# A change to a kernel

A Trainium2 kernel in Tile. Each change is traced through the code before it is run; then its result is given, and at the end why.

## The inputs

From the reference program:

~~~python
D_MODEL = 1024
BATCH = 1
SEQ = 2048
DEPTH = 1
D_MIX = 2 * D_MODEL
A_HEADS = 16
A_HEAD_DIM = 64
A_WIDTH = A_HEADS * A_HEAD_DIM
A_ROT_DIM = A_HEAD_DIM // 4
DILATED_PATTERNS = ((128, 1), (512, 4), (2048, 16))
MLA_HEADS = 8
MLA_Q_RANK = 256
MLA_KV_RANK = 128
MLA_NOPE_DIM = 64
MLA_ROPE_DIM = 32
MLA_V_DIM = 64
MLA_WIDTH = MLA_HEADS * MLA_V_DIM
N_MEM = 256
MEM_HEADS = 4
MEM_HEAD_DIM = 128
MEM_WIDTH = MEM_HEADS * MEM_HEAD_DIM
ROPE_THETA = 500000.0
Q_BLOCK = 128
NORM_EPS = 1e-5
NEG_INF = -1e30
DEEPNORM_ALPHA = (2 * DEPTH) ** 0.25
DEEPNORM_BETA = (8 * DEPTH) ** -0.25
IN_SPLITS = (A_WIDTH, A_WIDTH, A_WIDTH, A_WIDTH,
             MLA_Q_RANK, MLA_KV_RANK, MLA_ROPE_DIM, MLA_WIDTH,
             MEM_WIDTH, MEM_WIDTH)
D_IN = sum(IN_SPLITS)
kernel_name = "hymba_dilated_mla_memory_deepnorm"
_first_inputs = setup_inputs
_narrow_inputs = setup_inputs
~~~

The reference program's inputs, by name, type and shape:

~~~text
x: float32 [1, 2048, 1024]
mem: float32 [1, 256, 1024]
positions: int32 [1, 2048]
g_emb: float32 [1024]
b_emb: float32 [1024]
w_in: float32 [1, 1024, 6048]
g_cq: float32 [1, 256]
g_ckv: float32 [1, 128]
w_uq: float32 [1, 256, 768]
w_ukv: float32 [1, 128, 1024]
w_mem_kv: float32 [1, 1024, 1024]
g_out_a: float32 [1, 1024]
g_out_b: float32 [1, 512]
g_out_m: float32 [1, 512]
w_out: float32 [1, 2048, 1024]
g_post: float32 [1, 1024]
b_post: float32 [1, 1024]
~~~

## The kernel

This version passes the check below. Parts that the changes do not touch are left out, as marked.

~~~python
import math
from collections import deque
from contextlib import ExitStack
import concourse.bass as bass
import concourse.tile as tile
from concourse import mybir
from concourse.masks import make_identity
from concourse._compat import with_exitstack
F32 = mybir.dt.float32
F32R = mybir.dt.float32r
F16 = mybir.dt.float16
BF16 = mybir.dt.bfloat16
I32 = mybir.dt.int32
# ... lines 14 to 18 left out
S, D, P = 2048, 1024, 128
NT, NCH, NQ = S // P, D // P, S // 512
AH, AE = 16, 64
BH, BR = 8, 32
MH = 4
EPS = 1e-5
# ... lines 25 to 36 left out
def two_pi_parts():
    import numpy as np
    parts, rest = [], 2.0 * math.pi
    for bits in (8, 8, 8):
# ... lines 41 to 43 left out
        parts.append(v)
        rest -= v
    parts.append(float(np.float32(rest)))
    return parts
@with_exitstack
def tile_layer(ctx: ExitStack, tc: tile.TileContext, x, mem, pos, invf, sgn, g_embT, b_embT, g_emb, b_emb, w_in,
# ... lines 50 to 55 left out
        for kind, (bufs, width) in kinds.items():
# ... lines 57 to 69 left out
    def scratch(name, shape, dt=F32):
        return dram.tile(shape, dt, name=name)
    qh_n = scratch("qh_n", [AH, AE, S])
    q_r = scratch("q_r", [AH, 2 * AE, S])
    k_n = scratch("k_n", [AH, 2 * AE, S + WRAP])
    kh_r = scratch("kh_r", [AH, AE, S])
    mraw = scratch("mraw", [AH, 48, P])
    mneg = scratch("mneg", [AH, S])
    va_d = scratch("va_d", [AH // 2, S + WRAP, 258], F16)
    un_a = scratch("un_a", [1, AH * AE], BF16)
    oa_d = scratch("oa_d", [3, S, AH * 65])
# ... lines 81 to 96 left out
    h_d = scratch("h_d", [S, D])
# ... lines 98 to 105 left out
    nc.vector.memset(eps_t, EPS)
# ... lines 107 to 110 left out
    def rsqrt(pool, dst, var, tag, bufs=2):
        shp = list(var.shape)
        sd = pool.tile(shp, F32, tag=tag + "a", bufs=bufs, name="rs_sd")
        nc.scalar.activation(sd, var, AF.Sqrt, bias=eps_t, scale=1.0)
        y0 = pool.tile(shp, F32, tag=tag + "b", bufs=bufs, name="rs_y0")
        nc.vector.reciprocal(y0, sd)
        t0 = pool.tile(shp, F32, tag=tag + "a", bufs=bufs, name="rs_t0")
        nc.vector.tensor_tensor(out=t0, in0=y0, in1=y0, op=ALU.mult)
        t1 = pool.tile(shp, F32, tag=tag + "c", bufs=bufs, name="rs_t1")
        nc.vector.scalar_tensor_tensor(out=t1, in0=var, scalar=EPS, in1=t0, op0=ALU.add, op1=ALU.mult)
        t2 = pool.tile(shp, F32, tag=tag + "a", bufs=bufs, name="rs_t2")
        nc.vector.tensor_scalar(out=t2, in0=t1, scalar1=-0.5, scalar2=1.5, op0=ALU.mult, op1=ALU.add)
        nc.vector.tensor_tensor(out=dst, in0=y0, in1=t2, op=ALU.mult)
    def mm3(ps, chunks, between=None):
        n = 3 * len(chunks)
        i = 0
        for sh, sl, mh, ml in chunks:
            if between is not None:
                between()
            for a, b in ((sh, mh), (sh, ml), (sl, mh)):
                nc.tensor.matmul(ps, R(a), R(b), start=(i == 0), stop=(i == n - 1))
                i += 1
    fill = deque()
    def step():
        if fill:
            f = fill.popleft()
# ... lines 137 to 141 left out
    def drain():
        while fill:
            step()
    def paced(idle, rate):
        calls = [0]
        def between():
            calls[0] += 1
            k = calls[0] - idle
            if k > 0:
                for _ in range(int(k * rate) - int((k - 1) * rate)):
# ... lines 152 to 158 left out
    def split_weights(pool, src, n, tag="w", raws=1):
# ... lines 160 to 164 left out
        nc.gpsimd.tensor_tensor(out=R(wl[:]), in0=raw, in1=wh, op=ALU.subtract)
        return wh, wl
    def value_block(vpool, chunks, vnat, unscale_row, dst, vt_bufs=1, both=False):
# ... lines 168 to 177 left out
        nc.vector.tensor_scalar(out=am[:, 0:1].bitcast(I32), in0=am[:, 1:2].bitcast(I32), scalar1=0x7F800000,
                                scalar2=None, op0=ALU.bitwise_and)
        nc.vector.tensor_scalar(out=am[:, 2:3], in0=am[:, 0:1], scalar1=2.0 ** -13, scalar2=None, op0=ALU.mult)
# ... lines 181 to 186 left out
        for n in range(NQ):
            c = slice(n * 512, (n + 1) * 512)
            nc.scalar.activation(vh[:, c], vt[:, c], AF.Copy, scale=am[:, 3:4])
            nc.vector.scalar_tensor_tensor(out=vl[:, c], in0=vt[:, c], scalar=am[:, 3:4], in1=vh[:, c],
                                           op0=ALU.mult, op1=ALU.subtract)
        def turn(half, src, o):
            def go():
# ... lines 194 to 202 left out
                if half == 1 and o and dst is not None:
                    dst_t = dst.rearrange("(t p) c -> p t c", p=P)
# ... lines 205 to 210 left out
    with ExitStack() as p1:
# ... lines 212 to 223 left out
        def norm_in(p0, g):
            ts = slice(2 * g, 2 * g + 2)
            xs, mvs = [], p0.tile([P, 2, 2], F32, tag="mv", bufs=2, name="mv")
            for i in range(2):
                t = 2 * g + i
                xt = p0.tile([P, D], F32, tag="xt", bufs=6, name="xt")
                nc.sync.dma_start(out=xt, in_=x[t * P:(t + 1) * P, :])
                layer_stats(p0, xt, mvs[:, i, :])
                xs.append(xt)
            nc.vector.tensor_copy(stats[:, 0, ts], mvs[:, :, 0])
            rsqrt(p0, stats[:, 1, ts], mvs[:, :, 1], "rs")
            for i in range(2):
                t = 2 * g + i
                nc.vector.tensor_scalar(out=xs[i], in0=xs[i], scalar1=stats[:, 0, t:t + 1], scalar2=stats[:, 1, t:t + 1],
                                        op0=ALU.subtract, op1=ALU.mult)
            n, half = g // 2, slice(256 * (g % 2), 256 * (g % 2) + 256)
            for c in range(0, NCH, 2):
# ... lines 241 to 249 left out
                nc.gpsimd.tensor_tensor(out=R(hl[n][:, c:c + 2, half]), in0=hf, in1=hh[n][:, c:c + 2, half], op=ALU.subtract)
        def weights(b):
            wh, wl = split_weights(wpool, w_in[b], D)
# ... lines 253 to 259 left out
        class Sink:
# ... lines 261 to 267 left out
            def take(self, src, n):
# ... lines 269 to 274 left out
                if self.is_q:
                    lr = self.lr[:].rearrange("p (r j) -> p r j", r=16)[:, :, n * 32:(n + 1) * 32]
                    nc.vector.tensor_tensor(out=R(lr), in0=to_r(src), in1=to_r(hi[:]), op=ALU.subtract)
                else:
                    lo = sk.tile([P, 512], F32, tag="st_l", name="st_l")
                    nc.vector.tensor_tensor(out=R(lo[:]), in0=src, in1=hi, op=ALU.subtract)
# ... lines 281 to 288 left out
        def tables():
            with tc.tile_pool(name="tg", bufs=1, reuse_waits="tile", side="right") as p0:
                pi32 = p0.tile([P, 384], I32, name="pi32")
# ... lines 292 to 295 left out
                pf = p0.tile([P, 384], F32, name="pf")
                nc.vector.tensor_copy(pf, pi32)
                ang = p0.tile([P, 384], F32, name="ang")
                nc.vector.tensor_scalar(out=ang[:, 0:128], in0=pf[:, 0:128], scalar1=fq[:, 0:1], scalar2=None, op0=ALU.mult)
                nc.vector.tensor_scalar(out=ang[:, 128:384], in0=pf[:, 128:384], scalar1=fq[:, 1:2], scalar2=None, op0=ALU.mult)
                for which, turn in ((0, 0.25), (1, 0.0)):
                    k0 = p0.tile([P, 384], F32, tag="tk", bufs=2, name="k0")
                    nc.vector.tensor_scalar(out=k0, in0=ang, scalar1=1.0 / (2.0 * math.pi), scalar2=turn, op0=ALU.mult, op1=ALU.add)
                    k1 = p0.tile([P, 384], F32, tag="tk", bufs=2, name="k1")
                    nc.vector.tensor_scalar(out=k1, in0=k0, scalar1=MAGIC, scalar2=None, op0=ALU.add)
                    k2 = p0.tile([P, 384], F32, tag="tk", bufs=2, name="k2")
                    nc.vector.tensor_scalar(out=k2, in0=k1, scalar1=-MAGIC, scalar2=None, op0=ALU.add)
                    r = ang
                    for i, c in enumerate(two_pi_parts()):
                        r2 = p0.tile([P, 384], F32, tag="tr", bufs=2, name="r2")
                        nc.vector.scalar_tensor_tensor(out=r2, in0=k2, scalar=-c, in1=r, op0=ALU.mult, op1=ALU.add)
                        r = r2
                    r3 = p0.tile([P, 384], F32, tag="tr", bufs=2, name="r3")
                    nc.vector.tensor_scalar(out=r3, in0=r, scalar1=math.pi * 2 * turn, scalar2=None, op0=ALU.add)
# ... lines 315 to 326 left out
        def rotary(is_q):
# ... lines 328 to 330 left out
            for n in range(NQ):
                tb = []
                for which in range(2):
                    t = ro.tile([P, 512], F32, tag=f"trg{which}", name="trg")
                    nc.sync.dma_start(out=t, in_=AP(trig_d[which], n * 512, [[0, 16], [S, 8], [1, 512]]))
                    tb.append(t)
# ... lines 337 to 339 left out
                for first, other, op, sink in ((pa, pb, ALU.subtract, sa), (pb, pa, ALU.add, sb)):
                    t1 = ro.tile([P, 512], F32, tag="rp1", name="rp1")
                    nc.vector.tensor_tensor(out=t1, in0=first, in1=cos, op=ALU.mult)
                    t2 = ro.tile([P, 512], F32, tag="rp2", name="rp2")
                    nc.vector.tensor_tensor(out=t2, in0=other, in1=sin, op=ALU.mult)
# ... lines 345 to 348 left out
        with tc.tile_pool(name="sk", bufs=2, reuse_waits="tile", side="right") as sk:
            with tc.tile_pool(name="p0", bufs=1, side="right") as p0:
# ... lines 351 to 366 left out
            with tc.tile_pool(name="ro", bufs=1, reuse_waits="tile", side="right") as ro:
                rotary(False)
                with tc.tile_pool(name="sl", bufs=2, reuse_waits="tile", side="right") as sl:
# ... lines 370 to 372 left out
        def gate_chunk(g, w, n, between):
# ... lines 374 to 376 left out
            nc.vector.tensor_scalar(out=sg, in0=sg, scalar1=gO[:, g:g + 1], scalar2=None, op0=ALU.mult)
# ... lines 378 to 382 left out
        with tc.tile_pool(name="va", bufs=2, reuse_waits="tile", side="right") as va:
# ... lines 384 to 386 left out
            ge, be = row(va, g_emb, D, "ge"), row(va, b_emb, D, "be")
            def natural(t):
                ht = va.tile([P, D], F32, tag="hn", bufs=2, name="hn")
                nc.sync.dma_start(out=ht, in_=x[t * P:(t + 1) * P, :])
                nc.vector.tensor_scalar(out=ht, in0=ht, scalar1=stats[:, 0, t:t + 1], scalar2=stats[:, 1, t:t + 1],
                                        op0=ALU.subtract, op1=ALU.mult)
                nc.gpsimd.tensor_tensor(out=ht, in0=ht, in1=ge, op=ALU.mult)
                nc.gpsimd.tensor_tensor(out=ht, in0=ht, in1=be, op=ALU.add)
                nc.sync.dma_start(out=h_d[t * P:(t + 1) * P, :], in_=ht)
            for b in range(8):
# ... lines 397 to 400 left out
                fill.extend([None] * 12 + [z for t in turns for z in (t, None)])
            gate_block(0, step)
            drain()
        with tc.tile_pool(name="gm", bufs=2, reuse_waits="tile", side="right") as gm:
            def window_mask(shape, coef, base_lo, base_hi, name):
                m = gm.tile([P, 256], BF16, bufs=1, name=name)
                n = shape[0] * shape[1]
                v = m[:, 0:n].rearrange("p (a b) -> p a b", a=shape[0])
                nc.gpsimd.memset(m, 0.0)
                nc.gpsimd.affine_select(out=v, in_=v, pattern=[[coef[0], shape[0]], [coef[1], shape[1]]], base=base_lo,
                                        channel_multiplier=-1, compare_op=ALU.is_ge, fill=NEG)
                nc.gpsimd.affine_select(out=v, in_=v, pattern=[[-coef[0], shape[0]], [-coef[1], shape[1]]], base=base_hi,
# ... lines 413 to 417 left out
            def maxima(pair):
# ... lines 419 to 423 left out
                for e in range(2):
# ... lines 425 to 427 left out
                    for t in range(16):
                        a, b = max(0, 8 * t - 4), min(128, 8 * t + 12)
                        z = a - (8 * t - 4)
                        jobs.append((q[:, t * P:(t + 1) * P], kr[:, :, a:b], wm1[:, :, z:z + b - a]))
# ... lines 432 to 464 left out
        def memory_kv(p0):
# ... lines 466 to 480 left out
            def finish(b, ps):
                t = p0.tile([P, 2, 256], F32, tag="mkv", bufs=2, name="mkv")
                if b < MH:
                    nc.scalar.copy(R(t[:, 0, :]), ps[:, 0:256])
                    nc.vector.tensor_tensor(out=R(t[:, 1, :]), in0=ps[:, 0:256], in1=t[:, 0, :], op=ALU.subtract)
                    nc.sync.dma_start(out=mkv_d[b], in_=t)
                    return
                vt = p0.tile([P, 256], F32, tag="mvt", bufs=2, name="mvt")
                nc.scalar.copy(vt, ps[:, 0:256])
                def turn():
                    pt = ps_x()
                    for i in range(2):
                        nc.tensor.transpose(pt[:, i * P:(i + 1) * P], vt[:, i * P:(i + 1) * P], ident)
                    pv = pt[:, 0:256].rearrange("p (k e) -> p k e", k=2)
                    nc.scalar.copy(R(t[:, :, 0:P]), pv)
                    nc.vector.tensor_tensor(out=R(t[:, :, P:2 * P]), in0=pv, in1=t[:, :, 0:P], op=ALU.subtract)
                    nc.sync.dma_start(out=mkv_d[b], in_=t)
                fill.insert(2, turn)
            def block(b):
                got = {}
# ... lines 501 to 518 left out
            for i, (_, parts) in enumerate(blocks):
                if i + 2 < len(blocks):
                    weigh, last = blocks[i + 2][0], parts[3]
# ... lines 522 to 524 left out
        with tc.tile_pool(name="pm", bufs=2, reuse_waits="tile", side="right") as pm:
# ... lines 526 to 529 left out
            for h in range(AH):
                ph = slice(8 * h, 8 * h + 8)
                nc.sync.dma_start(out=m1[ph, :], in_=AP(mraw[h], 0, [[256, 8], [1, 256]]))
                nc.sync.dma_start(out=m2[ph, :].rearrange("p (c u) -> p c u", c=4), in_=AP(mraw[h], 16 * P, [[64, 8], [512, 4], [1, 64]]))
                nc.sync.dma_start(out=m3[ph, :].rearrange("p (r j) -> p r j", r=16), in_=AP(mraw[h], 32 * P, [[16, 8], [128, 16], [1, 16]]))
# ... lines 535 to 541 left out
            nc.vector.tensor_scalar(out=R(mx3[:]), in0=mx2, scalar1=-1.0, scalar2=None, op0=ALU.mult)
            for h in range(AH):
# ... lines 544 to 547 left out
        with tc.tile_pool(name="ma", bufs=2, reuse_waits="tile", side="right") as ma:
            scale = P ** -0.5
            def memory_chunk(h, n, kk, mv, qh, ql):
# ... lines 551 to 555 left out
                def scores(i):
                    qs = slice(i * P, (i + 1) * P)
                    sc = ps_x()
                    mm3(sc[:, 0:256], [(qh[:, qs], ql[:, qs], kk[:, 0, :], kk[:, 1, :])])
                    nm = ma.tile([P, 2], F32, tag="mnm", bufs=4, name="mnm")
                    nc.vector.tensor_reduce(out=nm[:, 0:1], in_=sc[:, 0:256], axis=AX.X, op=ALU.max)
                    nc.vector.tensor_scalar(out=nm[:, 1:2], in0=nm[:, 0:1], scalar1=-scale, scalar2=None, op0=ALU.mult)
                    pr = ma.tile([P, 256], F32, tag="mpr", bufs=4, name="mpr")
                    den = ma.tile([P, 1], F32, tag="mdn", bufs=4, name="mdn")
                    nc.scalar.activation(pr, sc[:, 0:256], AF.Exp, bias=nm[:, 1:2], scale=scale, accum_out=den)
                    nc.vector.reciprocal(rd[:, i:i + 1], den)
                    prs[i] = pr
                def turn(i):
# ... lines 569 to 574 left out
                    nc.vector.tensor_tensor(out=R(ptl[:, :, qs]), in0=pv, in1=pth[:, :, qs], op=ALU.subtract)
                def values(i):
# ... lines 577 to 583 left out
                    nc.vector.scalar_tensor_tensor(out=om[:, i, :], in0=po[:, 0:128], scalar=rd[:, i:i + 1], in1=t,
                                                   op0=ALU.mult, op1=ALU.add)
# ... lines 586 to 589 left out
                S_, T_, V_ = ([at(f, i) for i in range(4)] for f in (scores, turn, values))
# ... lines 591 to 595 left out
            for h in range(MH):
# ... lines 597 to 601 left out
                for n in range(NQ):
# ... lines 603 to 606 left out
                    nc.vector.tensor_tensor(out=R(ql[:]), in0=ps, in1=qh, op=ALU.subtract)
                    fill.extend(memory_chunk(h, n, kk, mv, qh, ql))
            fill.extend(late)
            drain()
        with tc.tile_pool(name="cl", bufs=2, reuse_waits="tile", side="right") as cl:
# ... lines 612 to 617 left out
            for blocks, width, gain, dst in (((0, 1), 256, gq, (cqh_d, cql_d)), ((2,), 128, gk, (ckh_d, ckl_d))):
                ws = [weights(B_C + b) for b in blocks]
                def norm(n, raw, sqs, blocks=blocks, width=width, gain=gain, dst=dst):
# ... lines 621 to 624 left out
                    var = cl.tile([P, 512], F32, tag="var", bufs=1, name="var")
                    nc.vector.tensor_scalar(out=var, in0=pss, scalar1=1.0 / width, scalar2=None, op0=ALU.mult)
                    rs = cl.tile([P, 512], F32, tag="rs", bufs=1, name="rs")
                    rsqrt(cl, rs, var, "rq", 1)
                    for i in range(len(blocks)):
                        cn = cl.tile([P, 512], F32, tag="cn", bufs=1, name="cn")
                        nc.vector.scalar_tensor_tensor(out=cn, in0=raw[i], scalar=gain[:, i:i + 1], in1=rs, op0=ALU.mult, op1=ALU.mult)
# ... lines 632 to 634 left out
                        nc.gpsimd.tensor_tensor(out=R(lo[:]), in0=cn, in1=ch, op=ALU.subtract)
                        for d, t in zip(dst, (ch, lo)):
                            nc.sync.dma_start(out=(d[i] if len(blocks) > 1 else d[:])[:, c], in_=t)
                for n in range(NQ):
                    raw, sqs = [], []
                    for i, w in enumerate(ws):
# ... lines 641 to 645 left out
                        raw.append(cr)
                        sqs.append(sq)
                    fill.extend([None] * 3 + [lambda n=n, raw=raw, sqs=sqs, norm=norm: norm(n, raw, sqs)])
# ... lines 649 to 651 left out
            def bounds():
# ... lines 653 to 658 left out
                nc.vector.tensor_scalar(out=am[:, 2, :].bitcast(I32), in0=am[:, 1, :].bitcast(I32), scalar1=0x7F800000,
                                        scalar2=None, op0=ALU.bitwise_and)
                nc.vector.tensor_scalar(out=vscale[:, 0, :], in0=am[:, 2, :], scalar1=2.0 ** -13, scalar2=None, op0=ALU.mult)
# ... lines 662 to 666 left out
            fill.append(bounds)
            drain()
        with tc.tile_pool(name="kr", bufs=2, reuse_waits="tile", side="right") as cl:
# ... lines 670 to 672 left out
            for n in range(NQ):
                c = slice(n * 512, (n + 1) * 512)
                tb = []
                for which in range(2):
                    t = cl.tile([64, 512], F32, tag=f"kt{which}", bufs=1, name="kt")
                    nc.sync.dma_start(out=t, in_=AP(trig_d[which], 8 * S + n * 512, [[0, 4], [S, 16], [1, 512]]))
                    tb.append(t)
                ps = project(w, n, step)
                t1 = cl.tile([32, 512], F32, tag="k1", bufs=1, name="k1")
                nc.vector.tensor_tensor(out=t1, in0=ps[0:32, :], in1=tb[0][0:32, :], op=ALU.mult)
                t2 = cl.tile([32, 512], F32, tag="k2", bufs=1, name="k2")
                nc.vector.scalar_tensor_tensor(out=t2, in0=ps[32:64, :], scalar=sg[32:64, :], in1=tb[1][32:64, :], op0=ALU.mult, op1=ALU.mult)
                t3 = cl.tile([32, 512], F32, tag="k3", bufs=1, name="k3")
                nc.vector.tensor_tensor(out=t3, in0=t1, in1=t2, op=ALU.add)
# ... lines 687 to 689 left out
                nc.vector.tensor_tensor(out=R(kl[:]), in0=t3, in1=kh, op=ALU.subtract)
# ... lines 691 to 718 left out
        if True:
            with tc.tile_pool(name="up", bufs=2, side="right", reuse_waits="tile") as up:
                def all_weights(src, n, blocks, name):
                    hi = up.tile([P, blocks, n], F32, bufs=1, name=name + "h")
                    lo = up.tile([P, blocks, n], F32, bufs=1, name=name + "l")
                    for b in range(blocks):
# ... lines 725 to 727 left out
                        nc.gpsimd.tensor_tensor(out=R(lo[:, b, :]), in0=raw[:, 0:n], in1=hi[:, b, :], op=ALU.subtract)
# ... lines 729 to 734 left out
                def split_store(src, dh, dl, engine):
# ... lines 736 to 738 left out
                    engine.tensor_tensor(out=R(lo[:]), in0=src, in1=h, op=ALU.subtract)
                    nc.sync.dma_start(out=dh, in_=h)
                    nc.sync.dma_start(out=dl, in_=lo)
                def up_chunk(n):
# ... lines 743 to 769 left out
                    def rope(which):
# ... lines 771 to 774 left out
                        for first, other, op, r0 in ((pa, pb, ALU.subtract, 64), (pb, pa, ALU.add, 80)):
                            t1 = up.tile([P, 512], F32, tag="u1", bufs=1, name="u1")
                            nc.vector.tensor_tensor(out=t1, in0=first, in1=tb[:, 0, :], op=ALU.mult)
                            t2 = up.tile([P, 512], F32, tag="ul", name="u2")
                            nc.vector.tensor_tensor(out=t2, in0=other, in1=tb[:, 1, :], op=ALU.mult)
                            nc.gpsimd.tensor_tensor(out=t1, in0=t1, in1=t2, op=op)
                            split_store(t1[:], mqh_d[:, r0:r0 + 16, c], mql_d[:, r0:r0 + 16, c], nc.gpsimd)
                    def values(b):
# ... lines 783 to 786 left out
                        nc.vector.scalar_tensor_tensor(out=vl, in0=ps, scalar=vscale[:, 1, b:b + 1], in1=vh, op0=ALU.mult, op1=ALU.subtract)
# ... lines 788 to 800 left out
                    q, k, v, t = ([at(f, b) for b in range(4)] for f in (queries, keys, values, turn))
                    return [load] + [None] * 4 + [q[0], None, q[1], q[2], None, q[3], at(rope, 0), at(rope, 1), v[0], k[0], t[0],
                                                  v[1], k[1], t[1], v[2], k[2], t[2], v[3], k[3], t[3]]
                for n in range(NQ):
                    fill.extend(up_chunk(n))
                fill.popleft()()
# ... lines 807 to 820 left out
                    vsets[0] = value_set(vs0.enter_context(tc.tile_pool(name="vs0", bufs=1, side="right")))
                    vals0 = load_values(0)
                    ones_rows(sets[0])
                    for i in range(8):
                        repeat_parts(0, i)
    W2 = 1024
    def probabilities(pool, ps, scale, lo_engine, hi_engine=None, bufs=(4, 6), pair=None):
        pf = pool.tile([P, W2], F32, tag="pf", bufs=bufs[0], name="pf")
        nc.scalar.activation(pf, ps, AF.Exp, bias=shift_t, scale=scale)
        ph, pl = pair or [pool.tile([P, W2], F16, tag=tag, bufs=bufs[1], name=tag) for tag in ("ph", "pl")]
        if hi_engine is None:
            nc.scalar.activation(ph, ps, AF.Exp, bias=shift_t, scale=scale)
        else:
            hi_engine.tensor_copy(ph, pf)
        lo_engine.tensor_tensor(out=pl, in0=pf, in1=ph, op=ALU.subtract)
        return ph, pl
    def attend(po, items):
        n = len(items)
        for i, (ph, pl, v) in enumerate(items):
            nc.tensor.matmul(po[:, 0:65], ph, v[:, 0:65], start=(i == 0), stop=False, skip_group_check=True)
            nc.tensor.matmul(po[:, 0:64], ph, v[:, 65:129], start=False, stop=False, skip_group_check=True)
            nc.tensor.matmul(po[:, 0:65], pl, v[:, 0:65], start=False, stop=(i == n - 1), skip_group_check=True)
    class Pipeline:
        AHEAD = 3
        def __init__(self):
            self.wait = deque()
        def push(self, scores, values):
            finish = scores()
            if len(self.wait) == self.AHEAD:
                self.pop()
            self.wait.append((values, finish()))
        def pop(self):
            values, got = self.wait.popleft()
            values(got)
    pipe = Pipeline()
    def cut(pp, i):
        return pp[0][:, P * i:P * i + P], pp[1][:, P * i:P * i + P]
    hq = ctx.enter_context(tc.tile_pool(name="hq", bufs=1))
    class Head:
        def __init__(self, h):
            self.qh, self.ql, self.kl, self.kh = msets[h % 2]
            nc.gpsimd.memset(self.kh[96:97, :], 1.0)
            nc.sync.dma_start(out=self.qh[0:96, :], in_=mqh_d[h])
            nc.sync.dma_start(out=self.kh[0:64, :], in_=mkh_d[h])
# ... lines 865 to 891 left out
    lv = []
    def load_lv(pair):
        nc.sync.dma_start(out=lv[pair % 2][:].rearrange("p (t c) -> p t c", c=258), in_=vb_d[pair].rearrange("(t p) c -> p t c", p=P))
    def latent_units(h):
        def begin():
# ... lines 897 to 900 left out
            if h == 2:
                for t, src in rows4:
                    nc.sync.dma_start(out=t, in_=AP(src, 0, [[0, P], [1, t.shape[1]]]))
        vp = lv[h // 2 % 2][:].rearrange("p (t h c) -> p t h c", h=2, c=129)
        cur = heads[h]
        e = h % 2
        acc = {}
        def unit(n, k2):
            c = slice(n * 512, (n + 1) * 512)
            early = h == n == 0 and k2 < 2
            def scores():
                ps = bank("s")
                for i in range(2):
                    kc = slice((2 * k2 + i) * P, (2 * k2 + i + 1) * P)
                    b = ps[:, 512 * i:512 * i + 512]
# ... lines 916 to 925 stand in the diff
                if early:
                    return lambda: probabilities(da, ps, 96 ** -0.5, lo_eng(), pair=early_pairs[k2])
                return lambda: probabilities(la, ps, 96 ** -0.5, lo_eng(), bufs=(3, 5))
            def values(pp):
                if k2 == 0:
                    acc[n] = ps_o()
                po = acc[n]
                for j in range(2):
                    v = vp[:, 2 * k2 + j, e, :]
                    for i in range(4):
                        o = po[:, 65 * i:65 * i + 65]
                        ph, pl = cut(pp, 4 * j + i)
                        nc.tensor.matmul(o, ph, v[:, 0:65], start=(k2 == 0 and j == 0 and i == 0), stop=False, skip_group_check=True)
                        nc.tensor.matmul(o[:, 0:64], ph, v[:, 65:129], start=False, stop=False, skip_group_check=True)
                        nc.tensor.matmul(o, pl, v[:, 0:65], start=False, stop=(k2 == 7 and j == 1 and i == 3), skip_group_check=True)
                if k2 == 7:
                    pv = po[:, 0:260].rearrange("p (i c) -> p i c", c=65)
                    so = la.tile([P, 4, 64], F32, tag="lso", bufs=1, name="lso")
                    rd = la.tile([P, 4, 1], F32, tag="lrd", name="lrd")
                    nc.vector.reciprocal(rd, pv[:, :, 64:65])
                    nc.vector.tensor_tensor(out=so, in0=pv[:, :, 0:64],
                                            in1=rd[:].to_broadcast([P, 4, 64]), op=ALU.mult)
                    nc.sync.dma_start(out=ob_d[512 * n:512 * n + 512, h * 64:h * 64 + 64].rearrange("(t p) c -> p t c", p=P), in_=so)
            return scores, values
        for n in range(NQ):
            for k2 in range(8):
                if (n, k2) == (0, 0 if h else 2):
                    begin()
                if h < 5 and n in (1, 2):
                    if k2 == 0:
                        raws.append(load_raw(la, len(woh), 1))
                    if k2 == 6:
                        high(wo0, raws.pop())
                yield unit(n, k2)
    def all_heads():
        for h in range(BH):
            yield from latent_units(h)
    def maxima_ahead():
        for h in range(BH):
            for m in range(NQ):
                for i in range(16):
                    if 64 * h + 16 * m + i >= 16:
                        heads[h].max_step(m, i)
                        if i == 15:
                            heads[h].max_end()
                            ended.append((heads[h], m))
                        yield
# ... lines 973 to 977 left out
    ended = []
    ahead, mla = maxima_ahead(), all_heads()
    psum(ctx, o=(2, 1))
    p3, ps3 = ctx.enter_context(ExitStack()), ExitStack()
    if True:
# ... lines 983 to 986 left out
        da = p3.enter_context(tc.tile_pool(name="da", bufs=2, reuse_waits="tile"))
        def mask_tile(name):
            t = da.tile([P, 512], BF16, bufs=1, name=name)
            nc.gpsimd.memset(t, 0.0)
            return t
        def keep(t, c0, shape, coef, base, cm):
            v = t[:, c0:c0 + shape[0] * shape[1]].rearrange("p (a b) -> p a b", a=shape[0])
            nc.gpsimd.affine_select(out=v, in_=v, pattern=[[coef[0], shape[0]], [coef[1], shape[1]]], base=base,
                                    channel_multiplier=cm, compare_op=ALU.is_ge, fill=NEG)
        masks = {}
        for pat, shape, coef in ((1, (16, 8), (1, 16)), (2, (4, 32), (1, 4))):
# ... lines 998 to 1000 left out
            for c0 in (0, 256):
                keep(inner, c0, shape, coef, 0, -1)
                keep(inner, c0 + 128, shape, neg, 0, 1)
            keep(edge, 0, shape, neg, 0, 1)
            keep(edge, 0, shape, (0, 0), -64, 1)
            keep(edge, 128, shape, coef, 0, -1)
            keep(edge, 128, shape, (0, 0), 63, -1)
            keep(edge, 256, shape, coef, 0, -1)
            keep(edge, 384, shape, neg, 0, 1)
            masks[pat] = (inner, edge)
        diag = mask_tile("diag")
# ... lines 1012 to 1022 stand in the diff
                return
            if g == 0:
                nc.sync.dma_start(out=AP(oa_d[0], 130 * pair, [[W, P], [P * W, 16], [1, 130]]), in_=st)
                return
            for a in range(4):
                nc.sync.dma_start(out=AP(oa_d[1], 16 * a * W + 130 * pair, [[64 * W, 32], [W, 16], [1, 130]]), in_=st[32 * a:32 * a + 32])
        class Out:
            def __init__(self, pair, e, g):
                self.pair, self.e, self.g, self.stage, self.n, self.po, self.lo = pair, e, g, stage[g][pair % STB[g]], 0, None, 0
            def add(self, items):
# ... lines 1033 to 1037 left out
                if s == 5 or self.n == 16:
                    k = self.n - self.lo
                    nc.vector.tensor_copy(self.stage[:, self.lo:self.n, 65 * self.e:65 * self.e + 65],
                                          self.po[:, 0:65 * k].rearrange("p (t c) -> p t c", c=65))
                    self.po = None
                if self.n == 16 and self.e == 1:
                    store(self.pair, self.g, self.stage)
        def head_units(pair, e, vals):
# ... lines 1046 to 1048 left out
            def score(u, two):
                ps = bank("s")
                for i, (blocks, mask) in enumerate(two):
                    b = ps[:, 512 * i:512 * i + 512]
                    nc.tensor.matmul(b, ident_b, mask, start=True, stop=False, skip_group_check=True)
                    for kt, qt in ((ks, qs), (kk, q1)):
                        c0 = 0
                        for n, key, q_ap in blocks:
                            o, q = b[:, c0:c0 + n], q_ap(qt)
                            if len(q.shape) == 4:
                                o = o.rearrange("p (t a b) -> p t a b", t=q.shape[1], a=q.shape[2])
                            c0 += n
                            nc.tensor.matmul(o, R(kt[:, key]), R(q), start=False, stop=(kt is kk and c0 == 512), skip_group_check=True)
                return lambda: probabilities(da, ps, AE ** -0.5, *engines(u))
# ... lines 1063 to 1072 left out
            def unit1(u):
                def scores():
                    return score(u, [first1 if u == 0 else two1(4 * u), two1(4 * u + 2)])
                def values(pp):
                    if u == 0:
                        kp = []
                        for i, t in enumerate(pp):
                            c = da.tile([P, P], F16, tag=f"kp{i}", name="kp")
                            nc.gpsimd.tensor_copy(c, t[:, P:2 * P])
                            kp.append(c)
# ... lines 1083 to 1088 left out
                    for t in range(max(0, 4 * u - 1), 4 * u + 3):
                        out1.add([(*have[z, t], v1[:, (z - 1) % 16, ve]) for z in (t, t + 1)])
                    if u == 3:
                        out1.add([(*have[z, 15], v1[:, z - 1, ve]) for z in (15, 16)])
                return scores, values
            inner2, edge2 = masks[2]
            out2 = Out(pair, e, 1)
            def unit2(c):
# ... lines 1097 to 1101 left out
                def scores():
                    return score(4 + c, [([(2 * P, key2(4), q2win(slice(0, 4, 3))), (2 * P, key2(1), q2win(slice(0, 2)))], edge2),
                                         ([(2 * P, key2(2), q2win(slice(1, 3))), (2 * P, key2(3), q2win(slice(2, 4)))], inner2)])
                def values(pp):
                    for a, ka, b, kb in ((0, 4, 2, 1), (3, 1, 4, 2), (5, 2, 6, 3), (7, 3, 1, 4)):
                        out2.add([(*cut(pp, i), v2[:, kap - 1, c, ve]) for i, kap in ((a, ka), (b, kb))])
                return scores, values
            out3 = Out(pair, e, 2)
            def unit3(g):
                def scores():
                    return score(8 + g, [([(P, slice(r, r + 16 * 127 + 1, 16), (lambda t, r=r: t[:, r * P:(r + 1) * P]))
                                    for r in range(8 * g + 4 * b, 8 * g + 4 * b + 4)], diag) for b in range(2)])
                def values(pp):
                    for i in range(8):
                        out3.add([(*cut(pp, i), v3[:, 8 * g + i, ve])])
                return scores, values
            for u in range(4):
                yield unit1(u)
            for c in range(4):
                yield unit2(c)
            for g in range(2):
                yield unit3(g)
        def all_units():
            vals = vals0
            for h in range(AH):
                if h % 2 and h + 1 < AH:
# ... lines 1128 to 1131 left out
                if h + 1 < AH:
                    load_head(h + 1)
                    for i, unit in enumerate(units):
                        yield unit
                        for piece in PIECES.get(i, ()):
                            repeat_parts(h + 1, piece)
                        if h + 2 == AH and i == 4:
                            vs0.close()
                    if h + 2 == AH:
                        s0.close()
                else:
                    lvp = late.enter_context(tc.tile_pool(name="lv", bufs=1, side="right"))
                    lv.extend(lvp.tile([P, NT * 258], F16, name=f"lv{i}") for i in range(2))
# ... lines 1145 to 1147 left out
                    for i, unit in enumerate(units):
                        yield unit
                        if i in MAXU:
                            max_tile(head, MAXU.index(i))
                if h % 2 and h + 1 < AH:
# ... lines 1153 to 1163 left out
        with in_order(*EALL):
            for unit in all_units():
                pipe.push(*unit)
            heads[0].max_turn(0, bank("s"))
            early_pairs = [[lv[1][:, W2 * i:W2 * i + W2] for i in (2 * k, 2 * k + 1)] for k in range(2)]
            ps3.close()
            psum(ctx, s=(2, 2), x=(2, 1))
            for _ in range(2):
                pipe.push(*next(mla))
            pipe.pop()
# ... lines 1174 to 1181 stand in the diff
        gp, bp, ua, ub = (t for t, src in rows4)
        wo0 = p4.enter_context(tc.tile_pool(name="wo0", bufs=1))
        woh = []
        wol = []
        ys = [[wo0.tile([P, 2 * D], F32, name=f"y{i}_0") for i in "hl"]]
        finals = {}
        def load_raw(pool, c, bufs=2):
            raw = pool.tile([P, D], F32, tag="wo_raw", bufs=bufs, name="wo_raw")
            nc.sync.dma_start(out=raw, in_=w_out[c * P:(c + 1) * P, :])
            return raw
        def high(pool, raw):
            woh.append(pool.tile([P, D], F32, name=f"woh{len(woh)}"))
            nc.scalar.copy(R(woh[-1][:]), raw)
        def low(pool, raw, engine):
            c = len(wol)
            wol.append(pool.tile([P, D], F32, name=f"wol{c}"))
            engine.tensor_tensor(out=R(wol[c][:]), in0=raw, in1=woh[c], op=ALU.subtract)
        y_of, gates = {}, {}
        def load_gate(t, gt):
            gates[t] = gt
            nc.sync.dma_start(out=gt.rearrange("p (c s) -> p c s", c=NT),
                              in_=gate_d[:, t * P:(t + 1) * P].rearrange("(c p) s -> p c s", p=P))
        def prepare(t):
            rows = slice(t * P, (t + 1) * P)
            oa = fp.tile([P, 2, AH, 65], F32, tag="oa", name="oa")
            W = AH * 65
            nc.sync.dma_start(out=oa[:, 0], in_=AP(oa_d[0], t * P * W, [[W, 8], [8 * W, 16], [1, W]]))
            nc.sync.dma_start(out=oa[:, 1], in_=AP(oa_d[1], (512 * (t % 4) + t // 4) * W, [[64 * W, 8], [4 * W, 16], [1, W]]))
            y = y_of[t] = lv[0][:].bitcast(F32)[:, 0:2 * D]
            if t > 1:
                nc.sync.dma_start(out=y[:, 1024:1536], in_=ob_d[rows, :])
            nc.sync.dma_start(out=y[:, 1536:2048], in_=om_d[rows, :])
            if t > 1:
                load_gate(t, lv[1][:].bitcast(F32)[:, 0:2 * D])
            ht = finals[t] = fp.tile([P, D], F32, tag="ht", bufs=2, name="ht")
            nc.sync.dma_start(out=ht, in_=h_d[rows, :])
            yield
            nc.gpsimd.tensor_tensor(out=oa[:, 0], in0=oa[:, 0], in1=oa[:, 1], op=ALU.add)
# ... lines 1220 to 1232 stand in the diff
            if t <= 1:
                nc.sync.dma_start(out=y[:, 1024:1536], in_=ob_d[rows, :])
            yield
            nc.gpsimd.tensor_tensor(out=y[:, 1024:1536], in0=y[:, 1024:1536], in1=ub, op=ALU.mult)
            ss = fp.tile([P, 4], F32, tag="ss", bufs=2, name="ss")
            groups = ((0, 1024), (1024, 1536), (1536, 2048))
            junk = fp.tile([P, D], BF16, tag="junk", name="junk")
            for g, (a, b) in enumerate(groups):
                nc.scalar.activation(junk[:, 0:b - a], y[:, a:b], AF.Square, accum_out=ss[:, g:g + 1])
                if g != 1:
                    yield
            ms = fp.tile([P, 3], F32, tag="ms", bufs=2, name="ms")
            nc.vector.tensor_scalar(out=ms[:, 0:1], in0=ss[:, 0:1], scalar1=1.0 / 1024, scalar2=None, op0=ALU.mult)
            nc.vector.tensor_scalar(out=ms[:, 1:3], in0=ss[:, 1:3], scalar1=1.0 / 512, scalar2=None, op0=ALU.mult)
            rs = fp.tile([P, 3], F32, tag="rsg", bufs=2, name="rsg")
            rsqrt(fp, rs, ms, "rf")
            yield
            for g, (a, b) in enumerate(groups):
                nc.vector.tensor_scalar(out=y[:, a:b], in0=y[:, a:b], scalar1=rs[:, g:g + 1], scalar2=None, op0=ALU.mult)
        def turn(t, q, pt):
            for i in range(4):
                k = 4 * q + i
                nc.tensor.transpose(pt[:, i * P:(i + 1) * P], y_of[t][:, k * P:(k + 1) * P], ident)
            c = slice(512 * q, 512 * q + 512)
            yh, yl = ys[t % 2]
            y = y_of[t][:, c]
            nc.vector.tensor_tensor(out=y, in0=pt, in1=gates[t][:, c], op=ALU.mult)
            nc.scalar.copy(R(yh[:, c]), y)
            nc.vector.tensor_tensor(out=R(yl[:, c]), in0=y, in1=yh[:, c], op=ALU.subtract)
# ... lines 1262 to 1267 left out
        def products(t, halves, count=1):
            po, (yh, yl) = sums_of(t), ys[t % 2]
            for _ in range(count):
# ... lines 1271 to 1279 left out
        la = la_pool.enter_context(tc.tile_pool(name="la", bufs=2, reuse_waits="tile"))
        msets[1] = head_set(m1.enter_context(tc.tile_pool(name="m1", bufs=1)))
        w0, waiting, prep = [], [], [prepare(0), prepare(1)]
        def low_pool():
            m0.close()
            w0.append(late.enter_context(tc.tile_pool(name="wl0", bufs=1, side="right")))
        def next_low(load):
            if waiting:
                low(w0[0], waiting.pop(), nc.gpsimd)
            if load:
                waiting.append(load_raw(la, len(wol), 1))
        def plan(at, f, *args):
            planned.setdefault(at, []).append(lambda: f(*args))
        plan((7, 0, 0), low_pool)
        for i in range(9):
            plan((7, i // 4, 2 * (i % 4)), next_low, i < 8)
        for t, ats in enumerate(PREPS):
            for at in ats:
                plan(at, next, prep[t], None)
        for q in range(4):
            plan(TURN0[q], lambda q: turn(0, q, ps_x()), q)
        with in_order(*EALL):
            for unit in mla:
                pipe.push(*unit)
            m1.close()
            wr_pool = late.enter_context(ExitStack())
            wr = wr_pool.enter_context(tc.tile_pool(name="wr", bufs=1, side="right"))
            raws = [load_raw(wr, c, 4) for c in range(8, 12)]
            while pipe.wait:
                products(0, (0, 1), 1)
                pipe.pop()
        la_pool.close()
        with in_order(), tc.tile_pool(name="wo1", bufs=1) as rest, ExitStack() as tail:
            for c in range(8, NT):
                raw = raws.pop(0) if raws else load_raw(wr, c, 4)
                if c >= EARLY:
                    high(rest, raw)
                low(rest, raw, nc.gpsimd if c in (9, 12, 15) else nc.vector)
            wr_pool.close()
            yp = tail.enter_context(tc.tile_pool(name="y1", bufs=1))
            ys.append([yp.tile([P, 2 * D], F32, name=f"y{i}_1") for i in "hl"])
            for t in range(NT):
                if t + 1 < NT:
                    for _ in prep[1] if t == 0 else prepare(t + 1):
                        pass
                r, mv, bs = finals.pop(t), fp.tile([P, 2], F32, tag="mvf", name="mvf"), fp.tile([P, 2, 6], F32, tag="bs", name="bs")
                def residual(n):
                    c = slice(n * 512, (n + 1) * 512)
                    nc.vector.scalar_tensor_tensor(out=r[:, c], in0=r[:, c], scalar=ALPHA, in1=sums_of(t)[n], op0=ALU.mult, op1=ALU.add)
# ... lines 1329 to 1341 left out
                rr = fp.tile([P, 1], F32, tag="rrf", name="rrf")
                rsqrt(fp, rr, mv[:, 1:2], "rg")
                for n, engine in ((0, nc.gpsimd if t < NT - 1 else nc.vector), (1, nc.gpsimd)):
                    c = slice(n * 512, (n + 1) * 512)
                    nc.vector.tensor_scalar(out=r[:, c], in0=r[:, c], scalar1=mv[:, 0:1], scalar2=rr, op0=ALU.subtract, op1=ALU.mult)
                    engine.tensor_tensor(out=r[:, c], in0=r[:, c], in1=gp[:, c], op=ALU.mult)
                    engine.tensor_tensor(out=r[:, c], in0=r[:, c], in1=bp[:, c], op=ALU.add)
                nc.sync.dma_start(out=out[t * P:(t + 1) * P, :], in_=r)
_OUT = ((S, D), "float32")
def layouts(inp):
# ... lines 1352 to 1360 left out
    k1, k2 = list(range(4480, 4496)), list(range(4496, 4512))
    cols += (k1 + k2 + k2 + k1) * 2
    def blocks(a):
        r, c = a.shape
# ... lines 1365 to 1374 left out
    return {
# ... lines 1376 to 1382 left out
        "g_emb": f["g_emb"].reshape(1, D),
        "b_emb": f["b_emb"].reshape(1, D),
# ... lines 1385 to 1392 left out
        "g_post": f["g_post"].reshape(1, D),
        "b_post": f["b_post"].reshape(1, D),
    }
def kernel(**inputs):
# ... lines 1397 to 1401 left out
    args = [nc.dram_tensor(f"in_{n}_dram", a.shape, mybir.dt.from_np(a.dtype), kind="ExternalInput").ap() for n, a in arrays.items()]
    shape, dtype = _OUT
    args.append(nc.dram_tensor("out_0_dram", shape, mybir.dt.from_np(np.dtype(dtype)), kind="ExternalOutput").ap())
# ... lines 1405 to 1407 left out
    return r.results[0]["out_0_dram"].reshape(1, S, D)
~~~

## The check

Each version is built for the chip and then run in the instruction-level simulator with its race detector on. The run must end, and the outputs must be finite and agree with the reference within bounds. A version can fail by a data race, a semaphore race, a deadlock, NaN or inf, wrong values, a read of memory that it has not written, or a refusal by the build. The simulator fills memory that was never written with NaN and refuses most reads of bytes that still belong to an earlier tile. Tile gives a tile its slot at its first write; tiles of one tag take their slots in the order in which the code first writes them, while other ready work may be reordered; a deadlock over slots is found when the kernel is built. The race detector takes semaphore waits and drains, with what follows from them, as order. Queue order serves between TensorE's matmuls and transposes, except in the row-tile case below; on another engine it does not order a compute instruction's write after an earlier compute instruction's read, whatever the distance. It also counts as data races, when nothing orders them, two engines on one PSUM bank and 32-partition quadrant, reads included; two matmuls from different row tiles of one tiling mode into one bank and quadrant; and two Pool instructions in which different Q7 cores both read or both write the same 16 partitions, the cores being counted from each operand's start partition. A wait on an engine's compute instruction covers its earlier compute instructions. Most reads of SBUF or PSUM bytes last written under another tensor's name are refused, padding included.

## Change 1, to the kernel above

~~~diff
--- before.py
+++ after.py
@@ -916,10 +916,12 @@
                     nc.tensor.matmul(b, R(cur.kh[0:97, kc]), R(cur.qh[0:97, c]), start=True, stop=False)
                     nc.tensor.matmul(b, R(cur.kh[0:96, kc]), R(cur.ql[0:96, c]), start=False, stop=False)
                     nc.tensor.matmul(b, R(cur.kl[0:96, kc]), R(cur.qh[0:96, c]), start=False, stop=True)
-                    if i == 0 and ended:
+                    if i == 1 and ended:
                         last = ended.pop()
                         last[0].max_turn(last[1], ps_x())
-                for _ in range(3 if h == n == 0 and 2 <= k2 < 6 else 2):
+                    elif i == 0 and h == n == 0 and 2 <= k2 < 6:
+                        next(ahead, None)
+                for _ in range(2):
                     next(ahead, None)
                 for f in planned.get((h, n, k2), ()):
                     f()
@@ -1012,11 +1014,13 @@
         for r in range(4):
             keep(diag, r * P, (1, P), (0, 1), 64, -1)
             keep(diag, r * P, (1, P), (0, -1), 64, 1)
+        W, STB = AH * 65, (2, 2, 1)
+        stage = [[None] * n for n in STB]
+        for g, i in ((2, 0), (1, 1), (0, 1), (1, 0), (0, 0)):
+            stage[g][i] = da.tile([P, 16, 130], F32, bufs=1, name=f"so{g}_{i}")
         LO, HI, PIECES = (1, 5, 8), (0, 2, 4, 6, 8), {4: (0, 4), 5: (1, 5), 6: (2, 6), 7: (3, 7)}
         def engines(u):
             return nc.gpsimd if u in LO else nc.vector, nc.vector if u in HI else None
-        W, STB = AH * 65, (2, 2, 1)
-        stage = [[da.tile([P, 16, 130], F32, bufs=1, name=f"so{g}_{i}") for i in range(STB[g])] for g in range(3)]
         def store(pair, g, st):
             if g == 2:
                 nc.sync.dma_start(out=AP(oa_d[2], 130 * pair, [[16 * W, P], [W, 16], [1, 130]]), in_=st)
@@ -1174,8 +1178,8 @@
         p3.close()
     with ExitStack() as p4:
         EARLY, TURNS = 10, (11, 12, 13, 14)
-        PREPS = ((6,3,0),(6,3,3),(6,3,5),(6,3,7),(7,1,4),(7,1,6),(7,1,7),(7,2,0),(7,2,1)), ((7,3,0),(7,3,3),(7,3,4),(7,3,5),(7,3,6),(7,3,6))
-        TURN0 = ((7, 2, 2), (7, 2, 4), (7, 2, 6), (7, 2, 7))
+        PREPS = ((6,0,1),(6,0,5),(6,1,1),(6,1,5),(6,2,2),(6,2,5),(7,1,4),(7,1,6),(7,2,1),(7,2,3),(7,2,5)), ((7,3,4),(7,3,6),(7,3,7))
+        TURN0 = ((7, 3, 0), (7, 3, 1), (7, 3, 2), (7, 3, 3))
         fp = p4.enter_context(tc.tile_pool(name="fin", bufs=1, reuse_waits="tile"))
         rows4 = [(fp.tile([P, n], dt, name=name), src) for src, n, name, dt in
                  ((g_post, D, "gp", F32), (b_post, D, "bp", F32), (un_a, D, "ua", BF16), (un_b, 512, "ub", BF16))]
@@ -1220,13 +1224,17 @@
             nc.sync.dma_start(out=oa[:, 1], in_=oa_d[2, rows, :].rearrange("p (h c) -> p h c", c=65))
             yield
             nc.vector.tensor_tensor(out=oa[:, 0], in0=oa[:, 0], in1=oa[:, 1], op=ALU.add)
+            yield
             rd = fp.tile([P, AH, 1], F32, tag="rd", name="rd")
             nc.vector.reciprocal(rd, oa[:, 0, :, 64:65])
             ya = y[:, 0:1024].rearrange("p (h e) -> p h e", h=AH)
             nc.vector.tensor_tensor(out=ya, in0=oa[:, 0, :, 0:64], in1=rd[:].to_broadcast([P, AH, 64]), op=ALU.mult)
-            if t <= 1:
+            yield
+            if t == 0:
                 oa = fp.tile([P, 2, AH, 65], F32, tag="oa", name="oa")
                 load_gate(t, oa[:].rearrange("p g h c -> p (g h c)")[:, 0:2 * D])
+            elif t == 1:
+                load_gate(t, lv[1][:].bitcast(F32)[:, 0:2 * D])
             yield
             nc.gpsimd.tensor_tensor(out=y[:, 0:1024], in0=y[:, 0:1024], in1=ua, op=ALU.mult)
             yield
~~~

### Trace

1. The diff, in order.
 - Hunk 1, inside `scores()` of the latent units. `max_turn` moves from after the `i == 0` matmuls to after the `i == 1` matmuls. The third `next(ahead, None)` for head 0, n 0, k2 2 to 5 moves between the two halves. It touches PSUM kind x and the `ended` list.
 - Hunk 2. `stage` is built by a loop in another order; `W, STB` move up. It touches tiles so0_0 to so2_0 in pool da.
 - Hunk 3. `PREPS` and `TURN0` get new unit keys. It touches the time at which pieces of `prepare` and `turn` run, hence `lv[0]`, tag `oa` and `ys[0]`.
 - Hunk 4. `prepare` gains two yields, and its gate for t = 1 goes to `lv[1]` instead of a second `oa` tile.

2. Hunk 1, counts. Does any running maximum arrive late? `maxima_ahead` skips the first 16 indices, so head 0, m = 1 ends after 16 steps. Per unit of n = 0 the steps are 2, 2, 3, 3, 3, 3, which total 16 at the end of k2 = 5, as before. The append to `ended` is made there by the last of the two trailing calls, and the `max_turn` comes at k2 = 6, now at i = 1. The consumer, `cur.qh[0:97, c]` for n = 1, is first read at (0,1,0). Afterwards two steps per unit give m = 2 at (0,1,5), with its turn at (0,1,6), and m = 3 at (0,2,5). Head 1, m = 0 ends at step 64, in (0,3,5), and is turned at (0,3,6), before (1,0,0). The `elif` cannot lose a step: it asks for i == 0 while the `if` asks for i == 1. The bodies of `max_step` and `max_turn` are left out. In the printed lines, each half of `ps` has finished its three matmuls, with `stop=True`, before the inserted work.

3. Hunk 2. Is every stage entry filled? `STB = (2, 2, 1)` asks for (0,0), (0,1), (1,0), (1,1), (2,0); the tuple lists (2,0), (1,1), (0,1), (1,0), (0,0). All five are there, with the same distinct names, shape and `bufs=1`. `Out` indexes `stage[g][pair % STB[g]]`, unchanged. `store` reads `W` only when called. The total size is unchanged.

4. Hunks 3 and 4, number of calls. In `prepare` the yields are now: after the first loads (1), after the second `oa` load (2), after the vector add (3), after the `ya` product (4), after the gate load (5), after the `ua` product (6), after the `ob_d` load (7), after the squares of groups 0 and 2 (8, 9), and after `rsqrt` (10). Eleven `next` calls finish it, and `PREPS[0]` has eleven keys. `prep[1]` gets three calls, and the rest runs in `for _ in prep[1]`. The counts agree.

5. Is `ob_d` complete when call 7 reads rows 0 to 127? Call 7 is at (7,1,4). The values of unit (7,0,7) write `ob_d` for head 7, n = 0. `push` runs `scores()` first and pops the oldest of three waiting units afterwards, so (7,0,7) is popped in the push of (7,1,2). That precedes (7,1,4) in the code, so the dependency is a read after a write. Closed.

6. Tag `oa`, `bufs=1`. The tiles in order are the sums of t = 0, the gate of t = 0, and the sums of t = 1. The third is first written at (7,3,4). The gate is last read by `turn(0, 3, ...)` at (7,3,3). No slot cycle arises. The gate of t = 1 now goes to `lv[1]` in call 5 of `prep[1]`, which runs after the mla loop and after `while pipe.wait`, so head 7's reads of `lv[1]` come earlier. Closed.

7. Now the earliest key, (6,0,1). Call 1 of `prepare(0)` contains
 `y = y_of[t] = lv[0][:].bitcast(F32)[:, 0:2 * D]`
 and, without any condition,
 `nc.sync.dma_start(out=y[:, 1536:2048], in_=om_d[rows, :])`.
 Is `lv[0]` free by then? `vp = lv[h // 2 % 2]` gives heads 4 and 5 `lv[0]` (5 // 2 = 2, 2 % 2 = 0), while heads 6 and 7 use `lv[1]`. So the question is whether all of head 5's values were issued before this write.

8. Queue state. After the dilated units `wait` holds 3. Two mla pushes keep it at 3 and `pipe.pop()` leaves 2, namely (0,0,0) and (0,0,1). The push of (0,0,2) makes it 3 without a pop; every later push runs `scores()` with the three preceding units waiting. At (6,0,1) those are (5,3,6), (5,3,7) and (6,0,0). The `planned` callbacks run inside `scores()`, hence before `self.pop()`. The DMA is therefore traced before the values of (5,3,6), popped at the end of this push, and of (5,3,7), popped in the push of (6,0,2).

9. Do the bytes overlap? `y[:, 1536:2048]` in float32 is bytes 6144 to 8191 of the partition, float16 columns 3072 to 4095 of `lv[0]`. The values read `vp[:, 2 * k2 + j, e, :]`, columns 258·t + 129·e up to +128, with e = 1. For k2 = 6: t = 12 reads 3225 to 3353 and t = 13 reads 3483 to 3611. For k2 = 7: t = 14 reads 3741 to 3869 and t = 15 reads 3999 to 4127. The first three lie wholly inside the overwritten range, and 3999 to 4095 of the last does too.

10. Could the order still be rescued? Dependencies are taken from the traced accesses, so the DMA waits for earlier reads of `lv[0]`, and the later matmuls wait for the DMA. Everything is ordered: no race and no cycle, but the matmuls read the wrong contents. The bytes belong to the same tile `lv[0]`, seen through a bitcast, and have been written, so neither a stale-owner refusal nor an unwritten read applies. In the old schedule the first key was (6,3,0), long after (5,3,7) was popped at (6,0,2).

11. What do the matmuls see? The DMA comes from `nc.sync`; the Trainium skill's DMA page ties a cast to the GpSimd queue, so the bytes land as raw float32. Read as float16, each word gives two values. The high half of a moderate float32 is an ordinary float16 number. The low half is the lower mantissa bits, close to random for computed results, and its five float16 exponent bits are all ones about once in 32, which is NaN or inf. One tile row block has 129 columns on 128 partitions, about half of them low halves: some 8000 values, hence roughly 250 NaN or inf. They enter `nc.tensor.matmul(o, ph, v[:, 0:65], ...)` as the moving operand, and the sum over 128 partitions spreads each to every query row of its column.

12. Where it goes. For head 5, n = 3 the polluted `po` is multiplied by the reciprocal into `so` and stored in `ob_d[1536:2048, 320:384]`. Column 64, the denominator, is equally exposed. `prepare(12)` to `prepare(15)` read those rows, square and sum them, and so, if nothing stops the run earlier, whole output rows would become NaN.

13. Weighing. Hunks 1 and 2 and the yield counts close. The certain fault on every schedule is the premature write of `lv[0]` at (6,0,1), which comes before two pending value units of head 5. It is ordered, so it shows in numbers; float32 mantissas read as float16 make non-finite numbers far likelier than a merely wrong finite result. The forecast is NaN or inf, with finite wrong values as the lesser alternative.

Verdict before the run: it produces NaN or inf (chance of passing: 4 in 100).

### Result

The version produced NaN or inf.

~~~text
NonfiniteError: lv0_20604 has 112 nan elements, 1.3461538461538463%
~~~

## Trying a fix

Steps 7 to 9 found this: 112 NaN in `lv0_20604` at 1.346% means 8320 elements, 128 partitions by the 65 columns of `v[:, 0:65]`. Key `(6,0,1)` set it off. A repair needs the pop of (5,3,7), at (6,0,2), before the first call; `(6,0,3)` follows it.

~~~diff
--- before.py
+++ after.py
@@ -1179,5 +1179,5 @@
     with ExitStack() as p4:
         EARLY, TURNS = 10, (11, 12, 13, 14)
-        PREPS = ((6,0,1),(6,0,5),(6,1,1),(6,1,5),(6,2,2),(6,2,5),(7,1,4),(7,1,6),(7,2,1),(7,2,3),(7,2,5)), ((7,3,4),(7,3,6),(7,3,7))
+        PREPS = ((6,0,3),(6,0,5),(6,1,1),(6,1,5),(6,2,2),(6,2,5),(7,1,4),(7,1,6),(7,2,1),(7,2,3),(7,2,5)), ((7,3,4),(7,3,6),(7,3,7))
         TURN0 = ((7, 3, 0), (7, 3, 1), (7, 3, 2), (7, 3, 3))
         fp = p4.enter_context(tc.tile_pool(name="fin", bufs=1, reuse_waits="tile"))
~~~

At (6,0,3) only units of head 6 wait, and they read `lv[1]`, so the write to `lv[0]` follows every value read of head 5. The eleven calls, their order and all tile sizes stay the same. `prep[1]` writes `lv[0]` only after `turn(0, 3, ...)`. The remaining risk is a race or wrong value in later units or in the tail, which the stopped run never reached, perhaps through a left-out body. Chance of passing: 87 in 100.

The patched version passed the check.

The run confirms that moving the first key from (6,0,1) to (6,0,3) is enough under this check; the patched version was not run on a chip. The patch cures the fault: the DMA is now traced after head 5's last reads of `lv[0]`. It gives up two units of head start for the first loads of `prepare(0)`. The other hunks passed with it, but no run tested one alone.

## Why change 1 failed

Tile orders overlapping accesses to a tile as they are traced, so a reused buffer may be overwritten only after its last reader is issued. Before the change the key (6,3,0) protected these lines, since it came long after head 5's last values were popped. A chip would be harmed: the matmuls are ordered after the DMA and multiply the wrong bytes there too (not run).

The trace in hindsight. The trace's forecast of NaN or inf was right. Steps 7 to 9 decided it. Step 12 is false in "is equally exposed", said of the denominator: the bases 3225, 3483, 3741 and 3999 are odd, so column 64 falls on odd columns, the high halves, which are wrong but non-finite only for huge float32 values. The yield, step and queue counts recount correctly. Step 11 guessed random mantissas and took `om_d` as float32, whose declaration is left out; its estimate for 129 columns scales to about 128 for the first operand's 65, of which 32 are low halves, and 112 were seen. The result settles the doubt between non-finite and merely wrong numbers. The patched version passed with the other hunks in place, which agrees with the trace's finding that their counts close.

To carry over. When a change moves the first write of a borrowed buffer earlier in a software pipeline, list the units still waiting in the queue at that call and check that none of them reads the buffer's old contents.
